# Hybrid pooling, spatial gating and gated linear attention step with output projection

A Trainium2 kernel in Tile, and a series of changes to it. Each change is traced through the code, then its result is given.

The kernel projects prompt and sample tokens with split high and low float32r weights, and parks the results in DRAM tiles such as `z_q`, `z_k` and `z_gm`. In the second phase `gla` runs per head and half sequence in two lanes, "a" and "b". It builds a causal matrix `att` for four chunks of 128 from the levels in `LEVELS` plus a diagonal, then carries a state from chunk to chunk, while `project` is woven in beside it. The third phase merges the last branch projection in `post_c` and multiplies the merged result by `wout` in `out_phase`. PE writes PSUM tiles from `apsum` and `spsum`, the `dve`, `act` and `pool` engines consume and prepare tiles, and `sp` moves data. Tags with fixed `bufs` counts and tracked dependencies order all of it.

## The inputs

The reference program's inputs, by name, type and shape:

~~~text
x_prompt: float32 [1, 1024, 1024]
x_sample: float32 [1, 64, 1024]
state_pool: float32 [1, 1, 15, 512]
state_gla: float32 [1, 1, 4, 128, 256]
c_prompt: float32 [1, 1024]
c_sample: float32 [1, 1024]
ada_w: float32 [1, 1024, 3072]
ada_b: float32 [1, 3072]
pre_norm_g: float32 [1, 1024]
post_norm_g: float32 [1, 1024]
w_in: float32 [1, 1024, 8720]
pool_w: float32 [1, 4, 128, 128]
pool_scale: float32 [1, 512]
sgu_norm_g: float32 [1, 512]
sgu_w: float32 [1, 4, 128, 128]
sgu_b: float32 [1, 4, 128]
gla_wa2: float32 [1, 16, 512]
gla_ba: float32 [1, 512]
gla_norm_g: float32 [1, 256]
w_oa: float32 [1, 512, 1024]
w_ob: float32 [1, 512, 1024]
w_oc: float32 [1, 1024, 1024]
w_out: float32 [1, 1024, 1024]
~~~

## The kernel

This version passes the check below. Parts that the changes do not touch are left out, as marked.

~~~python
from contextlib import ExitStack
import concourse.bass as bass
import concourse.tile as tile
from concourse import mybir
from concourse._compat import with_exitstack
F32 = mybir.dt.float32
F32R = mybir.dt.float32r
BF16 = mybir.dt.bfloat16
U8 = mybir.dt.uint8
AF = mybir.ActivationFunctionType
ALU = mybir.AluOpType
AX = mybir.AxisListType
PSUM = bass.MemoryType.PSUM
P = 128
D = 1024
KB = D // P
TH = 512
NS = 64
SH = NS // 2
PC = TH + SH
CH = PC // 2
EPS = 1e-6
HIST = 15
LEVELS = (64, 32, 16, 8, 4, 2, 1)
WINDOWS = (2, 4, 8, 16)
O_A, O_GA, O_U, O_VB, O_GB = 0, 512, 1024, 1536, 2048
O_Q, O_K, O_VC, O_GC, O_ZLR, O_GM = 2560, 3072, 3584, 4608, 5632, 5648
UC = 256
BLK = PC + 16
AHEAD = 400
LATER = 1
N3 = 43
NCF = P + 64 + P
@with_exitstack
def tile_hybrid_pool_sgu_gla_step(
    ctx: ExitStack,
    tc: tile.TileContext,
    x_prompt,
    x_sample,
# ... lines 40 to 69 left out
):
    nc = tc.nc
    act, dve, pool, pe, sp = nc.scalar, nc.vector, nc.gpsimd, nc.tensor, nc.sync
    adaw, win, woa, wob, woc, wout = ada_w[0], w_in[0], w_oa[0], w_ob[0], w_oc[0], w_out[0]
    cpool = ctx.enter_context(tc.tile_pool(name="cpool", bufs=1))
    mpool = ctx.enter_context(tc.tile_pool(name="mpool", bufs=1))
    bpool = ctx.enter_context(tc.tile_pool(name="bpool", bufs=1))
    dpool = ctx.enter_context(tc.tile_pool(name="dpool", bufs=1, space=bass.MemoryType.DRAM))
    first = ExitStack()
    c1pool = first.enter_context(tc.tile_pool(name="c1pool", bufs=1))
    serial = [0]
    cur = {}
    def nm(base):
        serial[0] += 1
        return f"{base}_{serial[0]}"
    def const(shape, dt, name):
        return cpool.tile(shape, dt, name=name, tag=name, bufs=1)
    def const1(shape, dt, name, bufs=1):
        return c1pool.tile(shape, dt, name=nm(name), tag=name, bufs=bufs)
    def dram(shape, name):
        return dpool.tile(shape, F32, name=name, tag=name, bufs=1)
    def blk(name="blk", dt=F32):
        return cur["blk"](name, dt)
    def stage(name, dt):
        return bpool.tile([P, BLK], dt, name=nm(name), tag="s", bufs=9)
    def extra(name, dt=F32):
        return bpool.tile([P, PC], dt, name=nm(name), tag="x", bufs=8)
    cur["blk"] = extra
    roles = {}
    def role(name, lane="", dt=F32):
        n = roles[name]
        return cur["p2"].tile([P, PC], dt, name=nm(name), tag=name + lane, bufs=n)
    def small(n, lane="a"):
        return mpool.tile([P, 8], F32, name=nm("sm"), tag="small" + lane, bufs=14)
    def scratch(lane="a"):
        return mpool.tile([P, 512], BF16, name=nm("scr"), tag="scr" + lane, bufs=1)
    def apsum(lane=""):
        return cur["aps"].tile([P, 512], F32, name=nm("aps"), tag="aps" + lane, bufs=cur["naps"])
    def spsum():
        return cur["sps"].tile([P, 2, 512], F32, name=nm("sps"), tag="sps", bufs=cur["nsps"])
    def halves(ap):
        return ap.rearrange("p (c n) -> p c n", c=2)
    cf = const([P, NCF], F32, "cf")
    one = cf[:, 0:P]
    recip = cf[:, P : P + 64].rearrange("p (g w) -> p g w", g=4)
    ident = cf[:, P + 64 :]
    rows = extra("rows")[:58, 0:P]
    cols = const([P, 58], F32, "cols")
    for dst, src in (
        (rows[38:46, :], c_prompt),
# ... lines 120 to 125 left out
    ):
        sp.dma_start(dst, src.rearrange("o (r c) -> (o r) c", c=P))
    sp.dma_start(cf, cst_f32)
    bar = extra("bar")[:4, 0:P]
    sp.dma_start(bar, gla_ba.rearrange("o (r c) -> (o r) c", c=P))
    nhalf = const([P, 8], F32, "nhalf")
    dve.memset(nhalf, -0.5)
# ... lines 133 to 136 left out
    ccv = const([P, 16], F32, "ccv")
    cc = const([P, KB, 2], F32, "cc")
    cc4 = const([P, KB, 4], F32R, "cc4")
    mod_a = const([P, KB, 2], F32, "mod_a")
    mod_b = const([P, KB, 2], F32, "mod_b")
    ada_col = cols[:, 0:24]
    preg_col = cols[:, 24:32]
    def columns():
# ... lines 145 to 148 left out
        dve.tensor_copy(ba_col, ps[:, 64:68])
        dve.tensor_scalar(pscale, cols[:, 32:36], 0.5, None, op0=ALU.mult)
        dve.tensor_scalar(glag, cols[:, 36:38], 0.5 * P ** -0.5, None, op0=ALU.mult)
        act.activation(th_c, cols[:, 38:54], AF.Tanh, scale=0.5)
        dve.scalar_tensor_tensor(ccv, th_c, 1.0, cols[:, 38:54], op0=ALU.add, op1=ALU.mult)
        dve.tensor_scalar(
            cc, ccv.rearrange("p (s k) -> p k s", s=2), 0.5, None, op0=ALU.mult
        )
        dve.tensor_copy(cc4[:, :, 0:2], cc)
        dve.tensor_sub(cc4[:, :, 2:4], cc, cc4[:, :, 0:2].bitcast(F32))
    def rstd_of(dst, ss, n, scale, rowsn=P):
        dve.tensor_scalar(dst[:rowsn, :n], ss, scale, EPS, op0=ALU.mult, op1=ALU.add)
        pool.tensor_tensor(dst[:rowsn, :n], dst[:rowsn, :n], nhalf[:rowsn, :n], op=ALU.pow)
    z_q = [dram([P, 2 * PC], f"z_q{i}") for i in range(4)]
    z_k = [dram([P, 2 * PC], f"z_k{i}") for i in range(4)]
    z_bc = [dram([P, 2 * TH], f"z_bc{i}") for i in range(4)]
    z_v = [[dram([P, 4, 256], f"z_v{i}_{j}") for j in range(2)] for i in range(4)]
    z_vs = [dram([NS, 256], f"z_vs{i}") for i in range(4)]
    z_gc = [dram([P, 2 * PC], f"z_gc{i}") for i in range(8)]
    z_gm = [dram([P, 2 * PC], f"z_gm{i}") for i in range(24)]
    z_ya = [dram([P, 2 * PC], f"z_ya{i}") for i in range(4)]
    z_yc = [dram([P, 2 * PC], f"z_yc{i}") for i in range(8)]
    z_gate = [[dram([P, 512], f"z_gate{i}{j}") for j in range(2)] for i in range(2)]
    z_ub = [dram([P, 2 * PC], f"z_ub{i}") for i in range(4)]
    z_m = [dram([P, 2 * PC], f"z_m{i}") for i in range(8)]
    z_yb = [dram([P, 2 * PC], f"z_yb{i}") for i in range(4)]
    later = []
    def put_later(dst, src):
        later.append([LATER, dst, src])
    def tick(steps=1):
        for e in later:
            e[0] -= steps
        while later and later[0][0] <= 0:
            _, dst, src = later.pop(0)
            sp.dma_start(dst, src)
    def store(dst, pc, t):
        put_later(dst[:, pc * PC : (pc + 1) * PC], t)
    def x_src(i):
        return x_sample[0] if i == 8 else x_prompt[0, i * P : (i + 1) * P, :]
    def y_dst(i):
        return y_sample[0] if i == 8 else y_prompt[0, i * P : (i + 1) * P, :]
# ... lines 190 to 212 left out
    def hblk(name, dt=F32R):
        return cur["hpool"].tile([P, PC], dt, name=nm(name), tag="h", bufs=56)
    def split(src, dst, hi_eng, lo_eng):
        hi, lo = dst
        if hi_eng is act:
            act.copy(hi, src)
        else:
            hi_eng.tensor_copy(hi, src)
        lo_eng.tensor_sub(lo, src, hi.bitcast(F32))
    Hb = {n: [None] * 4 for n in ("B11", "B21", "B22", "T1", "T2", "T3", "T4")}
    def late(name, dt=F32):
        return const1([P, 512], dt, "late", 4)
    xst = late("xst").rearrange("p (k n) -> p k n", k=KB)
    def x_sample_t(xt):
        ps = apsum()
        for k in range(KB):
            pe.transpose(
                ps[:, k * NS : (k + 1) * NS],
                xt[k // 4][:NS, (k % 4) * P : (k % 4 + 1) * P],
                ident[:NS, :NS],
            )
        act.copy(xst, ps.rearrange("p (k n) -> p k n", k=KB))
# ... lines 235 to 267 left out
        def put(name, src, he, le):
            hl = (alloc(name)[:, 0:PC], alloc(name)[:, 0:PC])
            split(src, hl, he, le)
            dst[name][j] = hl
# ... lines 272 to 295 left out
    def ada_shift_scale(q):
        n = 2 if q < 4 else 4
        acc = apsum()[0:n, :]
        for k in range(KB):
# ... lines 300 to 302 left out
            else:
                wh = cur["wpool"].tile(
# ... lines 305 to 372 left out
    def whl(name, tag):
        return cur["wpool"].tile(
            [P, 512], F32R, name=nm(name), tag=tag, bufs=cur["nw"]
        )
    turn = [0]
    def w_split(src, nkk):
        hi = whl("hi", "whi")[:, 0 : nkk * P].rearrange("p (k c) -> p k c", c=P)
        lo = whl("lo", "wlo")[:, 0 : nkk * P].rearrange("p (k c) -> p k c", c=P)
        turn[0] += 1
        with tc.high_priority(AHEAD):
            act.copy(hi, src)
            (pool if turn[0] % 3 == 0 else dve).tensor_sub(lo, src, hi.bitcast(F32))
        return hi, lo
    def s_unit(src, c0, Bb, nkk, post, off=0, feed=None):
        v = src.rearrange("(k two p) n -> two p k n", two=2, p=P)
        raw = []
        for j in range(2):
            r = cur["wpool"].tile([P, 4, UC], F32, name=nm("raw"), tag="wraw", bufs=cur["nraw"])
# ... lines 391 to 393 left out
        def A(i, j):
            return raw[j][:, :nkk, i * P : (i + 1) * P]
        def sf(a, b, sub):
            t = cur["wpool"].tile([P, 4, P], F32, name=nm("sf"), tag="wsf", bufs=cur["nsf"])
            t = t[:, :nkk, :]
            with tc.high_priority(AHEAD):
                (pool.tensor_sub if sub else pool.tensor_add)(t, a, b)
            return t
# ... lines 402 to 417 left out
        def product(ps, w, name, first):
            w = w_split(w, nkk)
            for kk in range(nkk):
                step(ps, w, name, kk, first)
        def view(t):
            return halves(t[:, off : off + PC])
# ... lines 424 to 609 left out
    def win_unit(c0, post, off=0):
        return s_unit(win, c0, Hb, 4, post, off)
    def keep(dst):
        def post(i, p, t):
            store(dst[i], p, t[:, 0:PC])
        return post
    def post_v(head):
        def post(i, p, t):
            ps = apsum()
            for c in range(4):
                pe.transpose(ps[:, c * P : (c + 1) * P], t[:, c * P : (c + 1) * P], ident)
            vt = blk("vt")
            act.copy(vt[:, 0:512], ps)
            put_later(
                z_v[head][p][:, :, i * P : (i + 1) * P],
                vt[:, 0:512].rearrange("p (c d) -> p c d", c=4),
            )
            ps = apsum()
            pe.transpose(ps[:SH, 0:P], t[:, TH:PC], ident)
            vs = const1([SH, P], F32, "vs", 2)
            act.copy(vs, ps[:SH, 0:P])
            put_later(z_vs[head][p * SH : (p + 1) * SH, i * P : (i + 1) * P], vs)
        return post
    def silu2(t):
        th = blk("th")[:, 0:PC]
        act.activation(th, t, AF.Tanh, scale=0.5)
        dve.scalar_tensor_tensor(t, th, 1.0, t, op0=ALU.add, op1=ALU.mult)
    def post_gc(head):
        def post(i, p, t):
            silu2(t[:, 0:PC])
            store(z_gc[2 * head + i], p, t[:, 0:PC])
        return post
    def post_gm(b0):
        def post(i, p, t):
            act.activation(t[:, 0:PC], t[:, 0:PC], AF.Tanh, scale=0.5)
            store(z_gm[b0 + i], p, t[:, 0:PC])
        return post
    st = {}
    def run_sum(e, n, w):
        cur_, step, base = e, 1, 0
        while step < w:
            nx = blk("run")
            dve.tensor_add(
                nx[:, base + step : n], cur_[:, base + step : n], cur_[:, base : n - step]
            )
            cur_, base, step = nx, base + step, step * 2
        return cur_
    def hist_out(dst, g, src):
        ps = apsum()
        pe.transpose(ps[:HIST, 0:P], src, ident)
        ho = const1([HIST, P], F32, "ho", 2)
        act.copy(ho, ps[:HIST, 0:P])
        put_later(dst[0, 0, :, g * P : (g + 1) * P], ho)
    def post_a(unit):
        def mean_minus(d, s, e, n, w):
            dve.scalar_tensor_tensor(
                d, s[:, HIST : HIST + n], 1.0 / w, e[:, HIST : HIST + n],
                op0=ALU.mult, op1=ALU.subtract,
            )
        def post(i, p, t):
            g = 2 * unit + i
            w = WINDOWS[g]
            es = st.get(("es", g))
            if es is None:
                es = st["es", g] = const1([P, HIST + NS], F32, "es", 2)
                dve.tensor_copy(es[:, 0:HIST], hist_s[:, g, :])
            dve.tensor_copy(
                es[:, HIST + p * SH : HIST + (p + 1) * SH], t[:, HIST + TH : HIST + PC]
            )
            if p == 0:
                dve.memset(t[:, 0:HIST], 0.0)
                tail = st["tail", g] = const1([P, HIST], F32, "tail", 2)
                dve.tensor_copy(tail, t[:, TH : TH + HIST])
            else:
                dve.tensor_copy(t[:, 0:HIST], st.pop(("tail", g)))
                hist_out(new_pool_prompt, g, t[:, TH : TH + HIST])
            s = run_sum(t, HIST + TH, w)
            d = blk("d")
            mean_minus(d[:, 0:TH], s, t, TH, w)
            if p == 0:
                dve.tensor_mul(d[:, 0:16], s[:, HIST : HIST + 16], recip[:, g, :])
                dve.tensor_sub(d[:, 0:16], d[:, 0:16], t[:, HIST : HIST + 16])
            ps = apsum()
            pe.matmul(ps, lc["plw"][:, g, :], d[:, 0:TH], start=True, stop=True)
            yp = st["yp", g, p] = blk("yp")
            act.activation(yp[:, 0:TH], ps, AF.Copy, scale=pscale[:, g : g + 1])
            if p == 1:
                st.pop(("es", g))
                hist_out(new_pool_sample, g, es[:, NS : NS + HIST])
                s = run_sum(es, HIST + NS, w)
                d = blk("ds")
                mean_minus(d[:, 0:NS], s, es, NS, w)
                ps = apsum()
                pe.matmul(ps[:, 0:NS], lc["plw"][:, g, :], d[:, 0:NS], start=True, stop=True)
                for q in range(2):
                    act.activation(
                        st["yp", g, q][:, TH:PC],
                        ps[:, q * SH : (q + 1) * SH],
                        AF.Copy,
                        scale=pscale[:, g : g + 1],
                    )
        return post
    def post_ga(unit):
        def post(i, p, t):
            g = 2 * unit + i
            silu2(t[:, 0:PC])
            yp = st.pop(("yp", g, p))
            pool.tensor_mul(t[:, 0:PC], t[:, 0:PC], yp[:, 0:PC])
            store(z_ya[g], p, t[:, 0:PC])
        return post
    def post_vb(unit):
        def post(i, p, t):
            g = 2 * unit + i
            gs = slice(g * P, (g + 1) * P)
            if not vtok:
                vtok.extend(extra("vtok")[:, 0:512] for _ in range(8))
                vtok.append(late("vtoks")[:NS, :])
            ps = apsum()
            for c in range(4):
                cs = slice(c * P, (c + 1) * P)
                pe.transpose(ps[:, cs], t[:, cs], ident)
            for c in range(4):
                cs = slice(c * P, (c + 1) * P)
                if c % 2:
                    dve.tensor_copy(vtok[4 * p + c][:, gs], ps[:, cs])
                else:
                    act.copy(vtok[4 * p + c][:, gs], ps[:, cs])
            ps = apsum()
            pe.transpose(ps[:SH, 0:P], t[:, TH:PC], ident)
            act.copy(vtok[8][p * SH : (p + 1) * SH, gs], ps[:SH, 0:P])
        return post
    vtok = []
    def layer_norm(v, m):
        s6 = small(6)
        dve.bn_stats(s6[:m, 0:6], v)
        mv = small(2)
        dve.bn_aggr(mv[:m, 0:2], s6[:m, 0:6])
        r = small(1)
        rstd_of(r, mv[:m, 1:2], 1, 1.0, m)
        dve.tensor_scalar(v, v, mv[:m, 0:1], r[:m, 0:1], op0=ALU.subtract, op1=ALU.mult)
    def sgu():
# ... lines 751 to 766 left out
        for g in range(4):
            dve.scalar_tensor_tensor(
# ... lines 769 to 771 left out
                sgub[:, g * P : g * P + NS],
                op0=ALU.mult,
                op1=ALU.add,
            )
        yield 3.0
        for p in range(2):
# ... lines 778 to 780 left out
            for g in range(4):
                ps = apsum()
                for c in range(4):
                    pe.matmul(
                        ps[:, c * P : (c + 1) * P],
                        vtok[4 * p + c][:, g * P : (g + 1) * P],
                        wmT[:, g, :],
                        start=True,
                        stop=True,
                    )
                t = stage("t", F32)
                dve.scalar_tensor_tensor(
                    t[:, 0:TH].rearrange("p (c i) -> p c i", c=4),
                    ps.rearrange("p (c i) -> p c i", c=4),
                    cols[:, 54 + g : 55 + g],
                    sgub[:, g * P : (g + 1) * P].unsqueeze(1).broadcast_to([P, 4, P]),
                    op0=ALU.mult,
                    op1=ALU.add,
                )
                dve.tensor_copy(t[:, TH:PC], ss[:, g, p * SH : (p + 1) * SH])
                y = load(z_ub[g], p * PC, PC, "ub", stage)
                pool.tensor_mul(t[:, 0:PC], t[:, 0:PC], y[:, 0:PC])
                store(z_yb[g], p, t[:, 0:PC])
                yield 1.5
    def post_u(unit):
        def post(i, p, t):
            st["u", 2 * unit + i, p] = t
        return post
    def post_gb(unit):
        def post(i, p, t):
            g = 2 * unit + i
            t = t[:, 0:PC]
            silu2(t)
            u = st.pop(("u", g, p))
            dve.scalar_tensor_tensor(t, t, 0.5, u[:, 0:PC], op0=ALU.mult, op1=ALU.mult)
            store(z_ub[g], p, t)
        return post
    def load(src, c0, n, name, alloc=None):
        t = (alloc or blk)(name, F32)
        sp.dma_start(t[:, 0:n], src[:, c0 : c0 + n])
        return t
    def level_factors(X, q, k, bc, W, s):
        def v(t):
            return t[:, :W].rearrange("p (b two s) -> p b two s", two=2, s=s)
        bv, xv, kv, qv = v(bc), v(X), v(k), v(q)
        ref = bv[:, :, 0, s - 1 : s].broadcast_to([P, W // (2 * s), s])
        dve.tensor_sub(xv[:, :, 1, :], bv[:, :, 1, :], ref)
        if s > 1:
            dve.tensor_sub(xv[:, :, 0, :], ref, bv[:, :, 0, :])
            act.activation(X[:, :W], X[:, :W], AF.Exp, scale=1.0 / 16)
            pool.tensor_mul(xv[:, :, 0, :], xv[:, :, 0, :], kv[:, :, 0, :])
        else:
            act.activation(xv[:, :, 1, :], xv[:, :, 1, :], AF.Exp, scale=1.0 / 16)
            pool.tensor_copy(xv[:, :, 0, :], kv[:, :, 0, :])
        dve.tensor_mul(xv[:, :, 1, :], xv[:, :, 1, :], qv[:, :, 1, :])
    def decayed(q, k, bc, W, L, alloc, lane):
        nch = W // L
        bv = bc[:, :W].rearrange("p (c t) -> p c t", t=L)
        E = small(nch, lane)
        act.activation(E[:, 0:nch], bv[:, :, L - 1], AF.Exp, scale=1.0 / 16)
        kd, qd = alloc("kd", F32), alloc("qd", F32)
        dve.tensor_sub(
            kd[:, :W].rearrange("p (c t) -> p c t", t=L),
            bv[:, :, L - 1 : L].broadcast_to([P, nch, L]),
            bv,
        )
        act.activation(kd[:, :W], kd[:, :W], AF.Exp, scale=1.0 / 16)
        pool.tensor_mul(kd[:, :W], kd[:, :W], k[:, :W])
        act.activation(qd[:, :W], bc[:, :W], AF.Exp, scale=1.0 / 16)
        pool.tensor_mul(qd[:, :W], qd[:, :W], q[:, :W])
        return E, kd, qd
    def snew(lane):
        return cur["p2"].tile([P, 256], F32, name=nm("S"), tag="S" + lane, bufs=4)
    attT, s_keep = [], []
    def gla_prep(head, h, lane, alloc):
        q = load(z_q[head], h * PC, TH, "q", alloc)
        k = load(z_k[head], h * PC, TH, "k", alloc)
        bc = load(z_bc[head], h * TH, TH, "bc", alloc)
        v = []
        for j in range(2):
            t = alloc("v", F32)[:, 0:512].rearrange("p (c d) -> p c d", c=2)
            sp.dma_start(t, z_v[head][h][:, 2 * j : 2 * j + 2, :])
            v += [t[:, 0, :], t[:, 1, :]]
        return (q, k, bc, v) + decayed(q, k, bc, TH, P, alloc, lane)
    def gla(head, h, n, prep=None):
        lane = "ab"[n % 2]
        q, k, bc, v, E, kd, qd = prep or gla_prep(
            head, h, lane, lambda name, dt: role(name, lane)
        )
        att = attT[n % 2]
        yield 2.0
        ps = apsum(lane)
        for c in range(4):
            pe.transpose(ps[:, c * P : (c + 1) * P], kd[:, c * P : (c + 1) * P], ident)
        ktok = role("ktok", lane)
        act.copy(ktok[:, 0:512], ps)
        for li, s in enumerate(LEVELS):
            X = role("X", lane)
            level_factors(X, q, k, bc, TH, s)
            ps = apsum(lane)
            for c in range(4):
                xc = X[:, c * P : (c + 1) * P]
                if s == 64:
                    pe.matmul(
                        ps[:64, c * P + 64 : (c + 1) * P], xc[:, 0:64], xc[:, 64:128],
                        start=True, stop=True,
                    )
                else:
                    pe.matmul(ps[:, c * P : (c + 1) * P], xc, xc, start=True, stop=True)
            if s == 64:
                dve.tensor_copy(
                    att[:64, :, 64:128], ps[:64, :].rearrange("p (c i) -> p c i", c=4)[:, :, 64:]
                )
            else:
                dve.copy_predicated(
                    att.rearrange("p c (b two s) -> p (c b) two s", two=2, s=s)[:, :, 1, :],
                    cm[:, li * 256 : (li + 1) * 256].rearrange("p (b s) -> p b s", s=s),
                    ps.rearrange("p (b two s) -> p b two s", two=2, s=s)[:, :, 1, :],
                )
            yield 2.0
        ps = apsum(lane)
        for c in range(4):
            cs = slice(c * P, (c + 1) * P)
            pe.matmul(ps[:, cs], k[:, cs], q[:, cs], start=True, stop=True)
        dve.copy_predicated(
            att,
            eye_m.unsqueeze(1).broadcast_to([P, 4, P]),
            ps.rearrange("p (c i) -> p c i", c=4),
        )
        yield 1.0
        osb = [role("osb", lane), role("osb", lane)]
        ss = small(4, lane)
        state = s_keep[head] if h == 1 else None
        for c in range(4):
            ps = apsum(lane)
            o, kv = ps[:, 0:256], ps[:, 256:512]
            cs = slice(c * P, (c + 1) * P)
            pe.matmul(kv, ktok[:, cs], v[c], start=True, stop=True)
            pe.matmul(o, att[:, c, :], v[c], start=True, stop=state is None)
            if state is not None:
                pe.matmul(o, qd[:, cs], state, start=False, stop=True)
            new = s_keep[head] if (c == 3 and h == 0) else snew(lane)
            if state is None:
                act.copy(new, kv)
            else:
                dve.scalar_tensor_tensor(
                    new, state, E[:, c : c + 1], kv, op0=ALU.mult, op1=ALU.add
                )
            state = new
            act.activation(scratch(lane)[:, 0:256], o, AF.Square, accum_out=ss[:, c : c + 1])
            dve.tensor_copy(osb[c // 2][:, (c % 2) * 256 : (c % 2 + 1) * 256], o)
            yield 1.2
        if h == 1:
            put_later(new_gla_prompt[0, 0, head], state)
        r = small(4, lane)
        rstd_of(r, ss[:, 0:4], 4, 1.0 / (256 * P))
        for c in range(4):
            o = osb[c // 2][:, (c % 2) * 256 : (c % 2 + 1) * 256]
            dve.tensor_scalar(o, o, r[:, c : c + 1], None, op0=ALU.mult)
        for b in range(2):
            g = load(z_gc[2 * head + b], h * PC, TH, "gc", lambda name, dt: role(name, lane))
            ps = apsum(lane)
            for c in range(4):
                o = osb[c // 2][:, (c % 2) * 256 + b * P : (c % 2) * 256 + (b + 1) * P]
                pe.transpose(ps[:, c * P : (c + 1) * P], o, ident)
            dve.scalar_tensor_tensor(
                g[:, 0:TH], ps, glag[:, b : b + 1], g[:, 0:TH], op0=ALU.mult, op1=ALU.mult
            )
            put_later(z_yc[2 * head + b][:, h * PC : h * PC + TH], g[:, 0:TH])
        yield 2.0
    def gla_sample(lane):
        W = 4 * NS
        q, k = role("q", lane), role("k", lane)
        for z, t in ((z_q, q), (z_k, k)):
            for head in range(4):
                sp.dma_start(
                    t[:, head * NS : (head + 1) * NS].rearrange("p (a n) -> p a n", a=2),
                    z[head].rearrange("p (a n) -> p a n", a=2)[:, :, TH:PC],
                )
        v = []
        for j in range(2):
            t = role("v", lane)[:, 0:512].rearrange("p (c d) -> p c d", c=2)
            for c in range(2):
                sp.dma_start(t[:NS, c, :], z_vs[2 * j + c])
            v += [t[:NS, 0, :], t[:NS, 1, :]]
        bc = bc_s.rearrange("p h t -> p (h t)")
        att = role("bc", lane)[:NS, 0 : 4 * NS].rearrange("p (c i) -> p c i", c=4)
        pool.memset(att, 0.0)
        E, kd, qd = decayed(q, k, bc, W, NS, lambda name, dt: role(name, lane), lane)
        ps = apsum(lane)
        for c in range(4):
            pe.transpose(ps[:NS, c * P : (c + 1) * P], kd[:, c * NS : (c + 1) * NS], ident)
        ktok = role("ktok", lane)
        act.copy(ktok[:NS, 0:512], ps[:NS, :])
        s0s = []
        for c in range(4):
            s0 = snew(lane)
            sp.dma_start(s0, state_gla[0, 0, c])
            s0s.append(s0)
            ps = apsum(lane)
            pe.matmul(
                ps[:, 0:256], ktok[:NS, c * P : (c + 1) * P], v[c], start=True, stop=True
            )
            new = snew(lane)
            dve.scalar_tensor_tensor(
                new, s0, E[:, c : c + 1], ps[:, 0:256], op0=ALU.mult, op1=ALU.add
            )
            put_later(new_gla_sample[0, 0, c], new)
        yield 4.0
        for li, s in enumerate(LEVELS):
            if s == 64:
                continue
            X = role("X", lane)
            level_factors(X, q, k, bc, W, s)
            ps = apsum(lane)
            for c in range(4):
                xc = X[:, c * NS : (c + 1) * NS]
                pe.matmul(ps[:NS, c * NS : (c + 1) * NS], xc, xc, start=True, stop=True)
            dve.copy_predicated(
                att.rearrange("p c (b two s) -> p c b two s", two=2, s=s)[:, :, :, 1, :],
                cm[:NS, li * 256 : (li + 1) * 256]
                .rearrange("p (c x) -> p c x", c=4)[:, :, 0:SH]
                .rearrange("p c (b s) -> p c b s", s=s),
                ps[:NS, 0:W].rearrange("p (c b two s) -> p c b two s", c=4, two=2, s=s)[
                    :, :, :, 1, :
                ],
# ... lines 1007 to 1009 left out
        for c in range(4):
            cs = slice(c * NS, (c + 1) * NS)
            pe.matmul(ps[:NS, cs], k[:, cs], q[:, cs], start=True, stop=True)
        dve.copy_predicated(
            att,
            eye_m[:NS, 0:NS].unsqueeze(1).broadcast_to([NS, 4, NS]),
            ps[:NS, 0:W].rearrange("p (c i) -> p c i", c=4),
        )
        osb = [role("osb", lane), role("osb", lane)]
        ss = small(4, lane)
        for c in range(4):
# ... lines 1021 to 1039 left out
        def cols_s(z):
            return z.rearrange("p (a n) -> p a n", a=2)[:, :, TH:PC]
# ... lines 1042 to 1052 left out
    def pair_of(src, alloc=blk):
        hl = (alloc("hi", F32R)[:, 0:PC], alloc("lo", F32R)[:, 0:PC])
        turn[0] += 1
        split(src, hl, act, pool if turn[0] % 3 == 0 else dve)
        return hl
    def branch_in(z):
        y = []
        for b in range(4):
            y.append([])
            for p in range(2):
                t = load(z[b], p * PC, PC, "y", extra)
                y[b].append(pair_of(t[:, 0:PC], cur["y"]))
        return y
    def yc_in(dst, allocs):
        for j in range(4):
            t = [
                [load(z_yc[2 * j + i], p * PC, PC, "y", extra)[:, 0:PC] for p in range(2)]
                for i in range(2)
            ]
            strassen_b(dst, j, t[0], t[1], lambda name: allocs[j](name, F32R))
            yield 1.0
    def w_unit(src, c0, nk, alloc=None):
        out = []
        for k0 in range(0, nk, 4):
            r = cur["wpool"].tile([P, 4, UC], F32, name=nm("raw"), tag="wraw", bufs=cur["nraw"])
            sp.dma_start(
                r, src[k0 * P : (k0 + 4) * P, c0 : c0 + UC].rearrange("(k p) n -> p k n", p=P)
            )
            for j in range(2):
                if alloc and (j + k0 // 4) % 2:
                    hi, lo = alloc("hi", F32R)[:, 0:512], alloc("lo", F32R)[:, 0:512]
                else:
                    hi, lo = whl("hi", "whi"), whl("lo", "wlo")
                hi, lo = (x.rearrange("p (k c) -> p k c", c=UC) for x in (hi, lo))
                s = r[:, 2 * j : 2 * j + 2, :]
                turn[0] += 1
                with tc.high_priority(AHEAD):
                    act.copy(hi, s)
                    (pool if turn[0] % 2 == 0 else dve).tensor_sub(lo, s, hi.bitcast(F32))
                out += [(hi[:, i, :], lo[:, i, :]) for i in range(2)]
        return out
    def project(br, y, src):
        nk = len(y)
        for unit in range(4):
            w = w_unit(src, unit * UC, nk)
            for b in range(2):
                for p in range(2):
                    ps = spsum()
                    for k in range(nk):
                        hi, lo = (x[:, b * P : (b + 1) * P] for x in w[k])
                        yh, yl = y[k][p]
                        for c in range(2):
                            cs = slice(c * CH, (c + 1) * CH)
                            o = ps[:, c, 0:CH]
                            pe.matmul(o, hi, yh[:, cs], start=(k == 0), stop=False)
                            pe.matmul(o, hi, yl[:, cs], start=False, stop=False)
                        for c in range(2):
                            cs = slice(c * CH, (c + 1) * CH)
                            pe.matmul(
                                ps[:, c, 0:CH], lo, yh[:, cs], start=False, stop=(k == nk - 1)
                            )
                    j = 2 * unit + b
                    th = load(z_gm[br * 8 + j], p * PC, PC, "gm", stage)
                    if br:
                        m = load(z_m[j], p * PC, PC, "m", stage)
                    tv = halves(th[:, 0:PC])
                    dve.scalar_tensor_tensor(
                        tv, tv, 1.0, ps[:, :, 0:CH], op0=ALU.add, op1=ALU.mult
                    )
                    if br:
                        pool.tensor_add(th[:, 0:PC], m[:, 0:PC], th[:, 0:PC])
                    store(z_m[j], p, th[:, 0:PC])
                    yield 6 * nk * 0.116
    mp = {}
    def m_pair(k, p, t):
        mp[k, p] = hl = pair_of(t, cur["y"] if k < 4 else blk)
        for j in range(2):
            pool.tensor_copy(
                ms[j][:, k, p * SH : (p + 1) * SH], hl[j][:, TH:PC].bitcast(F32)
            )
    def post_c(u):
        def post(i, p, t):
            j, t = 2 * u + i, t[:, 0:PC]
            th = load(z_gm[16 + j], p * PC, PC, "gm", extra)[:, 0:PC]
            dve.scalar_tensor_tensor(t, th, 1.0, t, op0=ALU.add, op1=ALU.mult)
            m = load(z_m[j], p * PC, PC, "m", extra)[:, 0:PC]
            pool.tensor_add(t, t, m)
            if u < 3:
                store(z_m[j], p, t)
            else:
                m_pair(j, p, t)
        return post
    ms = []
    def out_in():
        for k in range(6):
            for p in range(2):
                m_pair(k, p, load(z_m[k], p * PC, PC, "m", extra)[:, 0:PC])
                yield 1.0
    def out_phase():
        gate = {}
        for s in range(2):
            for j in range(2):
                gate[s, j] = stage("gate", F32)
                sp.dma_start(gate[s, j][:, 0:512], z_gate[s][j])
        ob = [[blk("ob"), blk("ob")] for _ in range(9)]
        ss = [small(4) for _ in range(9)]
        def finish(i, n):
            r = small(1)
            dve.tensor_reduce(r[:n, 0:1], ss[i][:n, 0:4], axis=AX.X, op=ALU.add)
            rstd_of(r, r[:n, 0:1], 1, 0.25 / D, n)
            for j in range(2):
                xt = stage("xr", F32)
                sp.dma_start(xt[:n, 0:512], x_src(i)[:, j * 512 : (j + 1) * 512])
                o = ob[i][j][:n, 0:512]
                dve.scalar_tensor_tensor(
                    o, o, r[:n, 0:1], xt[:n, 0:512], op0=ALU.mult, op1=ALU.add
                )
                sp.dma_start(y_dst(i)[:, j * 512 : (j + 1) * 512], o)
        for u in range(4):
            w = w_unit(wout, u * UC, KB, extra)
            for i in range(9):
                n = NS if i == 8 else P
                ps = spsum()[:n, 0, 0:UC]
                for k in range(KB):
                    if i == 8:
                        mh, ml = ms[0][:, k, :], ms[1][:, k, :]
                    else:
                        cs = slice((i % 4) * P, (i % 4 + 1) * P)
                        mh, ml = (x[:, cs] for x in mp[k, i // 4])
                    wh, wl = w[k]
                    pe.matmul(ps, mh, wh, start=(k == 0), stop=False)
                    pe.matmul(ps, mh, wl, start=False, stop=False)
                    pe.matmul(ps, ml, wh, start=False, stop=(k == KB - 1))
                act.activation(
                    scratch()[:n, 0:UC], ps, AF.Square, accum_out=ss[i][:n, u : u + 1]
                )
                cs = slice((u % 2) * UC, (u % 2 + 1) * UC)
                g = gate[(1 if i == 8 else 0, u // 2)]
                dve.tensor_mul(ob[i][u // 2][:n, cs], ps, g[:n, cs])
                if u == 3:
                    finish(i, n)
                yield 2.6
    def run(*gens):
        for g in gens:
            for _ in g:
                tick()
    def chain(*gens):
        for g in gens:
            yield from g
    def weave(main, side, ratio, finish=True):
        credit = 0.0
        for c in main:
# ... lines 1205 to 1214 left out
    def part(gen, n):
        for _ in range(n):
            try:
                yield next(gen)
            except StopIteration:
                return
# ... lines 1221 to 1232 left out
    with first as ph:
        cur["sps"] = ph.enter_context(tc.tile_pool(name="sps", bufs=1, space=PSUM))
        cur["aps"] = ph.enter_context(tc.tile_pool(name="aps", bufs=1, space=PSUM))
        cur["wpool"] = ph.enter_context(tc.tile_pool(name="wpool", bufs=1))
        cur["hpool"] = ph.enter_context(tc.tile_pool(name="hpool", bufs=1))
# ... lines 1238 to 1244 left out
        def feed(j):
            if j < 3:
                ada_shift_scale(j + 1)
            x_blocks(j)
        run(
            s_unit(win, O_Q, Hb, 4, keep(z_q[0:2]), feed=feed),
            decay(),
            win_unit(O_K, keep(z_k[0:2])),
        )
        late_consts()
        run(
            win_unit(O_Q + 256, keep(z_q[2:4])),
            win_unit(O_K + 256, keep(z_k[2:4])),
        )
# ... lines 1259 to 1272 left out
        run(win_unit(O_VB, post_vb(0)), win_unit(O_VB + 256, post_vb(1)))
        gm = [win_unit(O_GM + j * 256, post_gm(2 * j)) for j in range(12)]
        weave(sgu(), chain(*gm[0:3]), 3.0)
        gate_steps = ada_gate()
        for g in gm[3:10]:
            weave(g, part(gate_steps, 4), 1.0)
        run(gate_steps)
        tick(LATER)
        prep = gla_prep(0, 0, "a", extra)
        run(*gm[10:12])
        tick(LATER)
    def proj_ab():
        yield from project(0, branch_in(z_ya), woa)
        yield from project(1, branch_in(z_yb), wob)
    with ExitStack() as ph:
        cur["wpool"] = ph.enter_context(tc.tile_pool(name="wpool2", bufs=1))
        cur["nraw"], cur["nsf"], cur["nw"] = 3, 3, 3
        py = ph.enter_context(tc.tile_pool(name="py", bufs=1))
        def yblk(name, dt=F32R):
            return py.tile([P, PC], dt, name=nm(name), tag="y", bufs=17)
        cur["y"] = yblk
        projections = proj_ab()
        with ExitStack() as ph2:
            p2 = cur["p2"] = ph2.enter_context(tc.tile_pool(name="p2", bufs=1))
            cur["sps"] = ph2.enter_context(tc.tile_pool(name="sps2", bufs=1, space=PSUM))
            cur["aps"] = ph2.enter_context(tc.tile_pool(name="aps2", bufs=1, space=PSUM))
            cur["nsps"], cur["naps"] = 2, 2
            roles.update(q=1, k=1, bc=1, v=3, kd=1, qd=2, X=4, osb=2, gc=2, ktok=2)
            for i in range(2):
                a = p2.tile([P, 4, P], F32, name=nm("attT"), tag="attT", bufs=2)
                pool.memset(a, 0.0)
                attT.append(a)
            for i in range(4):
                s_keep.append(p2.tile([P, 256], F32, name=nm("sk"), tag="sk", bufs=4))
            makers = [lambda: gla(0, 0, 0, prep)]
            for n in range(1, 4):
                makers.append(lambda n=n: gla(n, 0, n))
            makers.append(lambda: gla_sample("a"))
            for n in range(5, 9):
                makers.append(lambda n=n: gla(n - 5, 1, n))
            weave(overlap(*makers), projections, 0.32, False)
            tick(LATER)
        with ExitStack() as ph3:
            p3 = ph3.enter_context(tc.tile_pool(name="p3", bufs=1))
            cur["blk"] = lambda name, dt: p3.tile([P, PC], dt, name=nm(name), tag="blk3", bufs=N3)
            cur["sps"] = ph3.enter_context(tc.tile_pool(name="sps3", bufs=1, space=PSUM))
            cur["aps"] = ph3.enter_context(tc.tile_pool(name="aps3", bufs=1, space=PSUM))
            cur["nsps"], cur["naps"] = 3, 2
            Cb = {n: [None] * 4 for n in Hb}
            weave(yc_in(Cb, (blk, blk, blk, yblk)), projections, 6.0)
            for u in range(4):
                if u == 3:
                    for j in range(2):
                        ms.append(
                            stage("ms", F32R)[:, 0:512].rearrange("p (k n) -> p k n", k=KB)
                        )
                run(s_unit(woc, u * UC, Cb, 4, post_c(u)))
            tick(LATER)
            run(out_in())
            run(out_phase())
            tick(LATER)
_INS = [
# ... lines 1335 to 1338 left out
_OUTS = [
# ... lines 1340 to 1342 left out
def _constants():
    import numpy as np
    f = np.ones((P, NCF), np.float32)
    for g, w in enumerate(WINDOWS):
        for t in range(16):
            f[:, P + g * 16 + t] = np.float32(1.0) / np.float32(min(w, t + 1))
    f[:, P + 64 :] = np.eye(P, dtype=np.float32)
    u = np.zeros((P, 7 * 256 + 2 * P), np.float32)
    j = np.arange(P)[:, None]
    i = np.arange(P)[None, :]
    for li, s in enumerate(LEVELS):
        ok = (j // (2 * s) == i // (2 * s)) & (j % (2 * s) < s) & (i % (2 * s) >= s)
        right = ok[:, (np.arange(P) % (2 * s)) >= s]
        u[:, li * 256 : (li + 1) * 256] = np.tile(right, (1, 4))
# ... lines 1357 to 1359 left out
def kernel(**inputs):
    import numpy as _np
    import concourse.bacc as _bacc
    import concourse.tile as _tile
    from concourse import mybir as _mybir
    from concourse.bass_utils import run_bass_kernel_spmd as _run
# ... lines 1366 to 1370 left out
    for name, a in given:
        arrays[f"in_{name}_dram"] = a
        args.append(
            nc.dram_tensor(
                f"in_{name}_dram", a.shape, _mybir.dt.from_np(a.dtype), kind="ExternalInput"
            ).ap()
        )
    for i, shape in enumerate(_OUTS):
        args.append(
            nc.dram_tensor(f"out_{i}_dram", shape, F32, kind="ExternalOutput").ap()
        )
    with _tile.TileContext(nc, schedule_with_timeline_sim=True) as tc:
        tile_hybrid_pool_sgu_gla_step(tc, *args)
    r = _run(nc, [arrays], core_ids=[0])
    return tuple(r.results[0][f"out_{i}_dram"] for i in range(len(_OUTS)))
~~~

## The check

Each version is built for the chip and then run in the instruction-level simulator with its race detector on. The run must end, and the outputs must be finite and agree with the reference within bounds. A version can fail by a data race (a PSUM bank conflict among them), a semaphore race, a deadlock, NaN or inf, wrong values, a read of memory that it has not written, or a refusal by the build. The simulator fills memory that was never written with NaN and refuses most reads of bytes that still belong to an earlier tile. Tile gives a tile its slot at its first write; tiles of one tag take their slots in the order in which the code first writes them, while other ready work may be reordered; a deadlock over slots is found when the kernel is built.

## Change 1, to the kernel above

~~~diff
--- before.py
+++ after.py
@@ -98,7 +98,7 @@
     roles = {}
     def role(name, lane="", dt=F32):
         n = roles[name]
-        return cur["p2"].tile([P, PC], dt, name=nm(name), tag=name + lane, bufs=n)
+        return cur["p2"].tile([P, TH], dt, name=nm(name), tag=name + lane, bufs=n)
     def small(n, lane="a"):
         return mpool.tile([P, 8], F32, name=nm("sm"), tag="small" + lane, bufs=14)
     def scratch(lane="a"):
@@ -850,7 +850,7 @@
         pool.tensor_mul(qd[:, :W], qd[:, :W], q[:, :W])
         return E, kd, qd
     def snew(lane):
-        return cur["p2"].tile([P, 256], F32, name=nm("S"), tag="S" + lane, bufs=4)
+        return cur["p2"].tile([P, 256], F32, name=nm("S"), tag="S" + lane, bufs={"a": 5, "b": 3}[lane])
     attT, s_keep = [], []
     def gla_prep(head, h, lane, alloc):
         q = load(z_q[head], h * PC, TH, "q", alloc)
@@ -862,6 +862,13 @@
             sp.dma_start(t, z_v[head][h][:, 2 * j : 2 * j + 2, :])
             v += [t[:, 0, :], t[:, 1, :]]
         return (q, k, bc, v) + decayed(q, k, bc, TH, P, alloc, lane)
+    def qone(head, h, lane):
+        R = cur["p2"].tile([P, 4, 192], F32, name=nm("R"), tag="R" + lane, bufs=1)
+        sp.dma_start(
+            R[:, :, 0:P],
+            z_q[head][:, h * PC : h * PC + TH].rearrange("p (c i) -> p c i", c=4),
+        )
+        return R
     def gla(head, h, n, prep=None):
         lane = "ab"[n % 2]
         q, k, bc, v, E, kd, qd = prep or gla_prep(
@@ -880,17 +887,22 @@
             ps = apsum(lane)
             for c in range(4):
                 xc = X[:, c * P : (c + 1) * P]
-                if s == 64:
-                    pe.matmul(
-                        ps[:64, c * P + 64 : (c + 1) * P], xc[:, 0:64], xc[:, 64:128],
-                        start=True, stop=True,
-                    )
+                if s >= 32:
+                    for b in range(64 // s):
+                        l, r = 2 * s * b, 2 * s * b + s
+                        pe.matmul(
+                            ps[l : l + s, c * P : c * P + s], xc[:, l : l + s], xc[:, r : r + s],
+                            start=True, stop=True,
+                        )
                 else:
                     pe.matmul(ps[:, c * P : (c + 1) * P], xc, xc, start=True, stop=True)
-            if s == 64:
-                dve.tensor_copy(
-                    att[:64, :, 64:128], ps[:64, :].rearrange("p (c i) -> p c i", c=4)[:, :, 64:]
-                )
+            if s >= 32:
+                for b in range(64 // s):
+                    l, r = 2 * s * b, 2 * s * b + s
+                    dve.tensor_copy(
+                        att[l : l + s, :, r : r + s],
+                        ps[l : l + s, :].rearrange("p (c i) -> p c i", c=4)[:, :, 0:s],
+                    )
             else:
                 dve.copy_predicated(
                     att.rearrange("p c (b two s) -> p (c b) two s", two=2, s=s)[:, :, 1, :],
@@ -928,7 +940,7 @@
                 )
             state = new
             act.activation(scratch(lane)[:, 0:256], o, AF.Square, accum_out=ss[:, c : c + 1])
-            dve.tensor_copy(osb[c // 2][:, (c % 2) * 256 : (c % 2 + 1) * 256], o)
+            act.copy(osb[c // 2][:, (c % 2) * 256 : (c % 2 + 1) * 256], o)
             yield 1.2
         if h == 1:
             put_later(new_gla_prompt[0, 0, head], state)
@@ -936,7 +948,7 @@
         rstd_of(r, ss[:, 0:4], 4, 1.0 / (256 * P))
         for c in range(4):
             o = osb[c // 2][:, (c % 2) * 256 : (c % 2 + 1) * 256]
-            dve.tensor_scalar(o, o, r[:, c : c + 1], None, op0=ALU.mult)
+            act.activation(o, o, AF.Copy, scale=r[:, c : c + 1])
         for b in range(2):
             g = load(z_gc[2 * head + b], h * PC, TH, "gc", lambda name, dt: role(name, lane))
             ps = apsum(lane)
~~~

The change narrows `role` tiles to `TH` columns, gives `snew` five buffers in lane "a" and three in lane "b", defines an uncalled `qone`, computes level 32 in blocks like level 64, and moves two `osb` steps to `act`. Two things are to be checked: whether every block copied from `ps` lands on its own entries of `att`, and whether the `snew` counts cover all states live in each lane.

At level s a key j lies in the left half and a query i in the right half of one block of 2s. For s = 64 the new loop has one pair (l, r), namely (0, 64); for s = 32 it has (0, 32) and (64, 96). Each matmul writes partitions l to l+s-1 and columns `c * P : c * P + s`. The copy reads exactly those, `[:, :, 0:s]`, into `att[l : l + s, :, r : r + s]`. Later `start=True` matmuls in the bank clear written bits but no data, as the Trainium skill states (PSUM — Partial Sum Buffer), so all four chunks stand when the copy reads them.

`gla_sample("a")` calls `snew` eight times, s0 and new in turn. Four s0 stay in `s0s`, and each new is read only by its own store, so one slot rotates beside the four: five in all.

Lane "b" runs only `gla`, for odd n. There `state` and `new` are live together, and `state` is last read by the output matmul and `dve.scalar_tensor_tensor` of the next chunk, or, after the last chunk for h = 1, by its store. Two live states fit in three slots.

Verdict: it passes the check.

Result: the version passed the check.

## Change 2, on top of change 1

~~~diff
--- before.py
+++ after.py
@@ -881,7 +881,8 @@
             pe.transpose(ps[:, c * P : (c + 1) * P], kd[:, c * P : (c + 1) * P], ident)
         ktok = role("ktok", lane)
         act.copy(ktok[:, 0:512], ps)
-        for li, s in enumerate(LEVELS):
+        R = qone(head, h, lane)
+        for li, s in enumerate(LEVELS[:-1]):
             X = role("X", lane)
             level_factors(X, q, k, bc, TH, s)
             ps = apsum(lane)
@@ -1309,7 +1310,7 @@
             cur["sps"] = ph2.enter_context(tc.tile_pool(name="sps2", bufs=1, space=PSUM))
             cur["aps"] = ph2.enter_context(tc.tile_pool(name="aps2", bufs=1, space=PSUM))
             cur["nsps"], cur["naps"] = 2, 2
-            roles.update(q=1, k=1, bc=1, v=3, kd=1, qd=2, X=4, osb=2, gc=2, ktok=2)
+            roles.update(q=1, k=1, bc=1, v=3, kd=1, qd=2, X=3, osb=2, gc=2, ktok=2)
             for i in range(2):
                 a = p2.tile([P, 4, P], F32, name=nm("attT"), tag="attT", bufs=2)
                 pool.memset(a, 0.0)
~~~

The change has `gla` load `R` through `qone`, runs its level loop over `LEVELS[:-1]`, and lowers the `X` role from four buffers to three. Two things are to be checked: whether `att` holds every entry that the output matmul needs, those of level 1 included, and whether three `X` buffers per lane serve both `gla` and `gla_sample` without a circular wait.

`LEVELS` ends in 1, so `enumerate(LEVELS[:-1])` runs s = 64 down to 2. An even key j and the query j+1 share every block of 4 or more in the same half, so only level 1 pairs them. The product of `k` and `q` after the loop is merged under `eye_m`, which is the diagonal alone. `R = qone(head, h, lane)` loads `R`, but no line of `gla` reads it.

Entries `att[j, c, j + 1]` for even j therefore keep the zero of `pool.memset(a, 0.0)`: 64 entries in each of four chunks. `pe.matmul(o, att[:, c, :], v[c], start=True, stop=state is None)` drops the preceding key for every odd query. Query 1 of a chunk loses its only earlier key in that chunk. The loss passes through `osb` and `z_yc` into the prompt output.

Each `X` is last read by its own level's matmuls, and no later `X` feeds an earlier one, so three buffers rotate freely. `gla_sample` still loops over all of `LEVELS`, and the states never read `att`, so the values that go wrong are the prompt's.

Verdict: it gives wrong values.

Result: the version gave wrong values.

~~~text
output 0 (1, 1024, 1024): relative error 1.015e-01 (under 2e-2 is asked for); farthest at (0, 7, 815): -2.5455856323242188 for -6.053185939788818
output 1 (1, 64, 1024): relative error 1.713e-06 (under 2e-2 is asked for); farthest at (0, 21, 243): 3.679612874984741 for 3.6795859336853027
output 2 (1, 1, 15, 512): relative error 7.400e-07 (under 2e-2 is asked for); farthest at (0, 0, 2, 125): 2.1467134952545166 for 2.1467185020446777
output 3 (1, 1, 4, 128, 256): relative error 2.499e-06 (under 2e-2 is asked for); farthest at (0, 0, 2, 121, 158): 11.042967796325684 for 11.0430326461792
output 4 (1, 1, 15, 512): relative error 7.620e-07 (under 2e-2 is asked for); farthest at (0, 0, 5, 91): 3.153122901916504 for 3.1531171798706055
[cut]
~~~

## Change 3, on top of change 1

~~~diff
--- before.py
+++ after.py
@@ -881,7 +881,8 @@
             pe.transpose(ps[:, c * P : (c + 1) * P], kd[:, c * P : (c + 1) * P], ident)
         ktok = role("ktok", lane)
         act.copy(ktok[:, 0:512], ps)
-        for li, s in enumerate(LEVELS):
+        R = qone(head, h, lane)
+        for li, s in enumerate(LEVELS[:-1]):
             X = role("X", lane)
             level_factors(X, q, k, bc, TH, s)
             ps = apsum(lane)
@@ -910,16 +911,26 @@
                     ps.rearrange("p (b two s) -> p b two s", two=2, s=s)[:, :, 1, :],
                 )
             yield 2.0
-        ps = apsum(lane)
-        for c in range(4):
-            cs = slice(c * P, (c + 1) * P)
-            pe.matmul(ps[:, cs], k[:, cs], q[:, cs], start=True, stop=True)
-        dve.copy_predicated(
-            att,
-            eye_m.unsqueeze(1).broadcast_to([P, 4, P]),
-            ps.rearrange("p (c i) -> p c i", c=4),
+        bv = bc[:, :TH].rearrange("p (c b two) -> p c b two", c=4, two=2)
+        odd = R[:, :, P:]
+        dve.tensor_sub(odd, bv[:, :, :, 1], bv[:, :, :, 0])
+        act.activation(odd, odd, AF.Exp, scale=1.0 / 16)
+        dve.tensor_mul(
+            odd, odd, q[:, :TH].rearrange("p (c b two) -> p c b two", c=4, two=2)[:, :, :, 1]
         )
-        yield 1.0
+        for c2 in range(2):
+            ps = apsum(lane)[:, 0:384].rearrange("p (c n) -> p c n", c=2)
+            for c in range(2):
+                cs = slice((2 * c2 + c) * P, (2 * c2 + c + 1) * P)
+                pe.matmul(ps[:, c, :], k[:, cs], R[:, 2 * c2 + c, :], start=True, stop=True)
+            av = att[:, 2 * c2 : 2 * c2 + 2, :]
+            dve.copy_predicated(av, eye_m.unsqueeze(1).broadcast_to([P, 2, P]), ps[:, :, 0:P])
+            dve.copy_predicated(
+                av.rearrange("p c (b two) -> p c b two", two=2)[:, :, :, 1],
+                cm[:, 6 * 256 : 6 * 256 + P].rearrange("p (c b) -> p c b", c=2),
+                ps[:, :, P:],
+            )
+        yield 2.0
         osb = [role("osb", lane), role("osb", lane)]
         ss = small(4, lane)
         state = s_keep[head] if h == 1 else None
@@ -1309,7 +1320,7 @@
             cur["sps"] = ph2.enter_context(tc.tile_pool(name="sps2", bufs=1, space=PSUM))
             cur["aps"] = ph2.enter_context(tc.tile_pool(name="aps2", bufs=1, space=PSUM))
             cur["nsps"], cur["naps"] = 2, 2
-            roles.update(q=1, k=1, bc=1, v=3, kd=1, qd=2, X=4, osb=2, gc=2, ktok=2)
+            roles.update(q=1, k=1, bc=1, v=3, kd=1, qd=2, X=3, osb=2, gc=2, ktok=2)
             for i in range(2):
                 a = p2.tile([P, 4, P], F32, name=nm("attT"), tag="attT", bufs=2)
                 pool.memset(a, 0.0)
~~~

The change takes level 1 out of `gla`'s loop, computes it with the diagonal in matmuls of `k` against `R`, whose last 64 columns per chunk hold decayed odd queries, and sets `X` to three buffers. Two things are to be checked: whether the `cm` slice selects exactly the level-1 entries in `ps[:, :, P:]`, and whether the single `R` buffer per lane is released before its next load.

Column block `li` = 6 of the mask belongs to s = 1. In `_constants`, `right` keeps the 64 odd columns i = 2b+1, where `ok` holds only for j = 2b, and `np.tile(right, (1, 4))` repeats them per chunk. The slice `cm[:, 6 * 256 : 6 * 256 + P]` is thus two chunks of 64. `odd` holds exp((bc[2b+1] - bc[2b]) / 16) times the odd query, so `ps[:, c, P + b]` is the key product for query 2b+1. It is copied to column 2b+1 of `av` at partition 2b alone, which is the level-1 entry. Two chunks of 192 floats take 1536 bytes, inside the 2 KiB bank that the Trainium skill gives (PSUM — Partial Sum Buffer).

`R` is written by the load and by the steps on `odd`, and last read by the four matmuls of the `c2` loop. Those need only `k`, `R` and `apsum` buffers, which the two `dve.copy_predicated` of each pass free. Nothing there waits for the lane's next `qone`, so the single slot is released and the next load takes it.

Verdict: it passes the check.

Result: the version passed the check.

## Change 4, on top of change 3

~~~diff
--- before.py
+++ after.py
@@ -98,7 +98,7 @@
     roles = {}
     def role(name, lane="", dt=F32):
         n = roles[name]
-        return cur["p2"].tile([P, TH], dt, name=nm(name), tag=name + lane, bufs=n)
+        return cur["p2"].tile([P, PC], dt, name=nm(name), tag=name + lane, bufs=n)
     def small(n, lane="a"):
         return mpool.tile([P, 8], F32, name=nm("sm"), tag="small" + lane, bufs=14)
     def scratch(lane="a"):
@@ -850,7 +850,7 @@
         pool.tensor_mul(qd[:, :W], qd[:, :W], q[:, :W])
         return E, kd, qd
     def snew(lane):
-        return cur["p2"].tile([P, 256], F32, name=nm("S"), tag="S" + lane, bufs={"a": 5, "b": 3}[lane])
+        return cur["p2"].tile([P, 256], F32, name=nm("S"), tag="S" + lane, bufs=3)
     attT, s_keep = [], []
     def gla_prep(head, h, lane, alloc):
         q = load(z_q[head], h * PC, TH, "q", alloc)
~~~

The change widens `role` tiles from `TH` back to `PC` columns and gives `snew` three buffers in both lanes. Two things are to be checked: whether the wider tiles fit in SBUF beside the `R` tiles, and whether three `Sa` buffers let `gla_sample` hold the states in `s0s` and write each `new` without a circular wait through the `apsum` buffers.

Per lane `roles` adds up to 18 tiles. With 544 floats each, 36 tiles take 78336 bytes; `attT` takes 4096, `sk` 4096, six `S` tiles 6144 and two `R` tiles 6144. The sum, 98816 bytes, is below the 99072 that the printed kernel places in `p2` (38 role tiles, eight `S`), so the pool fits.

In `gla_sample` the tag "Sa" is written in the order s0, new, s0, new, and so on. `s0s` keeps every s0 for the output loop behind the level loop. The first two new tiles leave after their stores, and their slots go to later tiles. After the third s0, all three slots hold s0 tiles, and the third new has none. Its `dve.scalar_tensor_tensor` is the only reader of the third `ps`, which keeps one of the two `apsum` buffers. The fourth product needs only `ktok` and `v[c]`, so it takes the other; its reader, the fourth new, stands behind the third.

The level-32 matmul now finds no `apsum` buffer. Without it `att` is never finished, the output loop never reads `s0s`, and no s0 slot returns. The circle is closed.

Verdict: it deadlocks.

Result: the version deadlocked.

~~~text
DeadlockException: Deadlock detected!
Tile bc_1823_11315 (needed by I-11316, InstDMACopy from kernel.py::820) is waiting for a slot of tag 'bca' of pool 'p2' (bufs=1); all of that tag's slots are held by bc_1719_10808.
Tile q_1821_11311 (needed by I-11312, InstDMACopy from kernel.py::820) is waiting for a slot of tag 'qa' of pool 'p2' (bufs=1); all of that tag's slots are held by q_1715_10792.
Tile X_1752_10953 (needed by I-10954, InstTensorTensor from kernel.py::827) is waiting for a slot of tag 'Xa' of pool 'p2' (bufs=3); all of that tag's slots are held by X_1739_10863, X_1748_10928, X_1750_10941.
Tile k_1822_11313 (needed by I-11314, InstDMACopy from kernel.py::820) is waiting for a slot of tag 'ka' of pool 'p2' (bufs=1); all of that tag's slots are held by k_1716_10793.
[cut]
~~~

## Change 5, on top of change 1

~~~diff
--- before.py
+++ after.py
@@ -98,7 +98,7 @@
     roles = {}
     def role(name, lane="", dt=F32):
         n = roles[name]
-        return cur["p2"].tile([P, TH], dt, name=nm(name), tag=name + lane, bufs=n)
+        return cur["p2"].tile([P, PC], dt, name=nm(name), tag=name + lane, bufs=n)
     def small(n, lane="a"):
         return mpool.tile([P, 8], F32, name=nm("sm"), tag="small" + lane, bufs=14)
     def scratch(lane="a"):
@@ -850,7 +850,7 @@
         pool.tensor_mul(qd[:, :W], qd[:, :W], q[:, :W])
         return E, kd, qd
     def snew(lane):
-        return cur["p2"].tile([P, 256], F32, name=nm("S"), tag="S" + lane, bufs={"a": 5, "b": 3}[lane])
+        return cur["p2"].tile([P, 256], F32, name=nm("S"), tag="S" + lane, bufs=4)
     attT, s_keep = [], []
     def gla_prep(head, h, lane, alloc):
         q = load(z_q[head], h * PC, TH, "q", alloc)
@@ -862,13 +862,6 @@
             sp.dma_start(t, z_v[head][h][:, 2 * j : 2 * j + 2, :])
             v += [t[:, 0, :], t[:, 1, :]]
         return (q, k, bc, v) + decayed(q, k, bc, TH, P, alloc, lane)
-    def qone(head, h, lane):
-        R = cur["p2"].tile([P, 4, 192], F32, name=nm("R"), tag="R" + lane, bufs=1)
-        sp.dma_start(
-            R[:, :, 0:P],
-            z_q[head][:, h * PC : h * PC + TH].rearrange("p (c i) -> p c i", c=4),
-        )
-        return R
     def gla(head, h, n, prep=None):
         lane = "ab"[n % 2]
         q, k, bc, v, E, kd, qd = prep or gla_prep(
@@ -940,7 +933,7 @@
                 )
             state = new
             act.activation(scratch(lane)[:, 0:256], o, AF.Square, accum_out=ss[:, c : c + 1])
-            act.copy(osb[c // 2][:, (c % 2) * 256 : (c % 2 + 1) * 256], o)
+            dve.tensor_copy(osb[c // 2][:, (c % 2) * 256 : (c % 2 + 1) * 256], o)
             yield 1.2
         if h == 1:
             put_later(new_gla_prompt[0, 0, head], state)
@@ -948,7 +941,7 @@
         rstd_of(r, ss[:, 0:4], 4, 1.0 / (256 * P))
         for c in range(4):
             o = osb[c // 2][:, (c % 2) * 256 : (c % 2 + 1) * 256]
-            act.activation(o, o, AF.Copy, scale=r[:, c : c + 1])
+            dve.tensor_scalar(o, o, r[:, c : c + 1], None, op0=ALU.mult)
         for b in range(2):
             g = load(z_gc[2 * head + b], h * PC, TH, "gc", lambda name, dt: role(name, lane))
             ps = apsum(lane)
~~~

The change restores `PC`-wide `role` tiles, four `snew` buffers in each lane and the `dve` instructions on `osb`, and removes the uncalled `qone`, keeping the blocked level 32. Two things are to be checked: whether four `Sa` buffers let `gla_sample` write every `new` while `s0s` stays live, and whether the restored `role` tiles and `snew` buffers fit together in SBUF.

In `gla_sample` the eight `snew` calls alternate s0 and new. The first two pairs fill four slots. The first and second new leave once stored; their slots go to the third s0 and the third new. The third new leaves in turn, and the fourth s0 takes its place. Now four s0 are live and only the fourth new waits, holding one `apsum` buffer through the `ps` that it has yet to read. The third product has been read, so the second of the `naps` = 2 buffers is free. The level and diagonal products pass through it one at a time, each released by its `dve.copy_predicated`. The output loop is thus reached, and when an s0 has had its last read, the fourth new takes that slot.

For space, each lane has 19 role tiles, so 38 tiles of 2176 bytes make 82688. `attT` adds 4096, `sk` 4096 and eight `S` tiles 8192. The total is 99072 bytes per partition, equal to what the printed kernel's `p2` holds, and no `R` tile is created.

Verdict: it passes the check.

Result: the version passed the check.

## Change 6, on top of change 3

~~~diff
--- before.py
+++ after.py
@@ -1156,9 +1156,9 @@
     def post_c(u):
         def post(i, p, t):
             j, t = 2 * u + i, t[:, 0:PC]
-            th = load(z_gm[16 + j], p * PC, PC, "gm", extra)[:, 0:PC]
+            th = load(z_gm[16 + j], p * PC, PC, "gm", stage)[:, 0:PC]
             dve.scalar_tensor_tensor(t, th, 1.0, t, op0=ALU.add, op1=ALU.mult)
-            m = load(z_m[j], p * PC, PC, "m", extra)[:, 0:PC]
+            m = load(z_m[j], p * PC, PC, "m", stage)[:, 0:PC]
             pool.tensor_add(t, t, m)
             if u < 3:
                 store(z_m[j], p, t)
@@ -1169,7 +1169,7 @@
     def out_in():
         for k in range(6):
             for p in range(2):
-                m_pair(k, p, load(z_m[k], p * PC, PC, "m", extra)[:, 0:PC])
+                m_pair(k, p, load(z_m[k], p * PC, PC, "m", stage)[:, 0:PC])
                 yield 1.0
     def out_phase():
         gate = {}
@@ -1192,7 +1192,7 @@
                 )
                 sp.dma_start(y_dst(i)[:, j * 512 : (j + 1) * 512], o)
         for u in range(4):
-            w = w_unit(wout, u * UC, KB, extra)
+            w = w_unit(wout, u * UC, KB, stage)
             for i in range(9):
                 n = NS if i == 8 else P
                 ps = spsum()[:n, 0, 0:UC]
~~~

The change moves the loads of `post_c` and `out_in`, and half of the split `wout` weights in `out_phase`, from `extra` tiles to `stage` tiles. Two things are to be checked: whether the nine buffers of tag "s" hold `ms`, `gate`, the weights and `xr` without a circular wait, and whether the `th` and `m` loads in `post_c` get their slots while `s_unit` still runs.

Tag "s" has `bufs=9`. `ms` holds two of them until the last unit, because i = 8 reads it in every unit. `out_phase` loads four `gate` tiles first, so six are taken. In `w_unit(wout, u * UC, KB, stage)` the test `(j + k0 // 4) % 2` is true for (k0, j) = (0, 1) and (4, 0); each asks for `hi` and `lo`, four tiles. Six plus four is ten. The first pair and the second `hi` fill nine, and the second `lo` waits.

That `lo` belongs to k = 4 and 5, which every i needs before its `stop`. The sums of i = 0, 1 and 2 stay open in the three `sps` buffers, and i = 3 gets none. The first pair is held for the matmuls of all nine i, the gates for `dve.tensor_mul` on finished sums, and `ms` for i = 8. No slot returns to `lo`, so the circle closes in the first unit.

In `post_c` each `th` and `m` has one reader, which needs only `t` and that tile and no further "s" slot; those loads do not close a circle.

Verdict: it deadlocks.

Result: the version deadlocked.

~~~text
DeadlockException: Deadlock detected!
Tile sps_2379_13969 (needed by I-13970, InstMatmult from kernel.py::1206) is waiting for a slot of tag 'sps' of pool 'sps3' (bufs=3); all of that tag's slots are held by sps_2373_13885, sps_2375_13913, sps_2377_13941.
Tile lo_2370_13878 (needed by I-13880, InstTensorTensor from kernel.py::1114) is waiting for a slot of tag 's' of pool 'bpool' (bufs=9); all of that tag's slots are held by gate_2332_13830, gate_2333_13832, gate_2334_13834, gate_2335_13836, hi_2366_13871, hi_2369_13877, lo_2367_13872, ms_2251_13462, ms_2252_13463.
Tile raw_2419_14409 (needed by I-14410, InstDMACopy from kernel.py::1101) is waiting for a slot of tag 'wraw' of pool 'wpool2' (bufs=3); all of that tag's slots are held by raw_2368_13875, raw_2391_14137, raw_2396_14147.
[cut]
~~~
